# A change to a kernel

A Trainium2 kernel in raw Bass. Each change is traced through the code before it is run; then its result is given, and at the end why.

## The inputs

From the reference program:

~~~python
D_MODEL = 1024
BATCH = 1
SEQ = 512
DEPTH = 2
GRID_W = 64
CTX_LEN = 256
N_MIXERS = 3
DN_ALPHA = (2 * DEPTH) ** 0.25
DN_BETA = (8 * DEPTH) ** -0.25
LN_EPS = 1e-5
RK_HEAD = 64
RK_HEADS = D_MODEL // RK_HEAD
RK_DECAY_LORA = 64
RK_ICLR_LORA = 64
RK_GATE_LORA = 128
RK_DECAY_SCALE = math.exp(-0.5)
RK_GN_EPS = 64e-5
POOL_WINDOWS = (2, 4, 8, 16)
POOL_GROUP = D_MODEL // len(POOL_WINDOWS)
GDN_HEAD = 128
GDN_HEADS = D_MODEL // GDN_HEAD
GDN_CONV = 4
GDN_CHUNK = 64
GDN_NORM_EPS = 1e-6
GDN_IN = 4 * D_MODEL + 4 * GDN_HEADS
D_FF = 2816
N_EXPERTS = 8
TOP_K = 2
D_FF_EXPERT = 1408
N_RWKV_LAYERS = len(range(0, DEPTH, N_MIXERS))
N_POOL_LAYERS = len(range(1, DEPTH, N_MIXERS))
N_GDN_LAYERS = len(range(2, DEPTH, N_MIXERS))
N_DENSE_LAYERS = len(range(0, DEPTH, 2))
N_MOE_LAYERS = len(range(1, DEPTH, 2))
DEPTH_2 = 1
HEAD_DIM = 64
MIX_WIDTH = D_MODEL
WIDTH_A = MIX_WIDTH // 2
WIDTH_B = MIX_WIDTH - WIDTH_A
N_HEADS_A = WIDTH_A // HEAD_DIM
CONV_WIDTH = 3
def setup_inputs(seed=0):
    out = dict(first_inputs(seed))
    for name, value in second_inputs(seed + 1).items():
        if name != "x":
            out[name + "_2"] = value
    return out
def setup_inputs(seed=0):
    import zlib
    import numpy as np
    out = dict(_drawn_inputs(seed))
    spreads = {}
    factors = {'ctx': 5.675,
     'c_ctx': 5.844,
     'rk_w1': 3.408,
     'rk_w2': 3.507,
     'rk_k_k': 6.218,
     'rk_lnx_g': 3.09,
     'rk_lnx_b': 8.0,
     'moe_router_b': 5.662,
     'norm1_g_2': 3.198,
     'q_norm_a_2': 8.0,
     'k_norm_a_2': 8.0,
     'q_norm_b_2': 8.0,
     'k_norm_b_2': 8.0,
     'lambda_q1_2': 3.799,
     'lambda_k1_2': 3.555,
     'lambda_q2_2': 4.277,
     'lambda_k2_2': 3.64,
     'conv_b_2': 5.056}
    for name, (base, spread) in spreads.items():
        noise = np.random.default_rng([zlib.crc32(name.encode()), seed]).standard_normal(out[name].shape)
        drawn = base * np.exp(spread * noise) if base else spread * noise
        out[name] = jnp.asarray(drawn.astype(out[name].dtype))
    for name, factor in factors.items():
        out[name] = (out[name] * factor).astype(out[name].dtype)
    return out
~~~

## The kernel

This version passes the check below. Parts that the changes do not touch are left out, as marked.

~~~python
from contextlib import ExitStack
import numpy as np
from concourse import mybir
from concourse.bass import AP, IndirectOffsetOnAxis, ds
F32 = mybir.dt.float32
I32 = mybir.dt.int32
F32R = mybir.dt.float32r
ALU = mybir.AluOpType
ACT = mybir.ActivationFunctionType
AX = mybir.AxisListType.X
P = 128
D = 1024
KT = D // P
SEQ = 512
CTX = 256
TOK = CTX + SEQ
# ... lines 17 to 20 left out
NE = 8
# ... lines 22 to 32 left out
GRID_W = 64
CH = 64
# ... lines 35 to 58 left out
    def __init__(self, sem, names, first=0):
        self.sem, self.names, self.next, self.first = sem, list(names), 0, first
        assert len(set(self.names)) == len(self.names)
    def at(self, name, it=0):
        return it * len(self.names) + self.names.index(name) + (1 + self.first)
# ... lines 64 to 67 left out
    def did(self, name):
        assert self.names[self.next % len(self.names)] == name, (name, self.names[self.next % len(self.names)])
        self.next += 1
        return self.sem, 1
class Ring:
    def __init__(self, nc, ctx):
# ... lines 74 to 79 left out
        self.split = [ctx.enter_context(nc.semaphore(f"w_split{s}")) for s in range(SLOTS)]
# ... lines 81 to 140 left out
        n, at, width = self.where(item)
        before = item - 2
# ... lines 143 to 151 left out
        n, at, width = self.where(item)
# ... lines 153 to 155 left out
    def up(self, pe, ps, n, hi, lo, entered=None):
# ... lines 157 to 193 left out
class Entry:
    def __init__(self, kernel, ctx, name, src, own, gamma, beta, layer, scale, shift, SQ, R, H, HH, HL):
        self.k, self.nc, self.src, self.own, self.SQ, self.R, self.H, self.HH, self.HL = kernel, kernel.nc, src, own, SQ, R, H, HH, HL
        self.gamma, self.beta, self.center = gamma, beta, beta is not None
        self.by, self.plus = (kernel.mod[:, layer, at:at + KT, 0] for at in (scale, shift))
        self.cols = kernel.sb(ctx, name + "_cols", 2, KT)
# ... lines 200 to 213 left out
        ps, src, SQ, mean = self.k.ps, self.src, self.SQ, self.k.con("mean")
# ... lines 215 to 229 left out
    def scalar(self, act, weights):
        S, dve_m, act_m = self.nc.scalar, self.dve_m, self.act_m
# ... lines 232 to 240 left out
        for k in range(KT):
            act.wait_ge(dve_m.sem, dve_m.at(f"n{k}"))
            S.activation(self.HH[:, k, :], self.own[:, k, :], ACT.Identity, bias=self.cols[:, 1, k:k + 1],
                         scale=self.cols[:, 0, k:k + 1]).then_inc(self.k.s_hi, 1)
            if k % 2:
                S.activation(self.H[:, k, :], self.own[:, k, :], ACT.Identity, bias=self.cols[:, 1, k:k + 1],
                             scale=self.cols[:, 0, k:k + 1]).then_inc(*act_m.did(f"h{k}"))
# ... lines 248 to 251 left out
    def vector(self, dve, weights):
        V, SQ, R, src, own, dve_m, act_m, ps = (self.nc.vector, self.SQ, self.R, self.src, self.own, self.dve_m, self.act_m, self.k.ps)
# ... lines 254 to 267 left out
        V.tensor_tensor(self.cols[:, 0, :], self.gamma, self.by, ALU.mult).then_inc(*dve_m.did("by"))
        if self.center:
            V.tensor_tensor(self.cols[:, 1, :], self.beta, self.by, ALU.mult).then_inc(*dve_m.did("scaled"))
            dve.wait_ge(dve_m.sem, dve_m.at("scaled"))
            V.tensor_tensor(self.cols[:, 1, :], self.cols[:, 1, :], self.plus, ALU.add).then_inc(*dve_m.did("plus"))
        else:
            V.tensor_copy(self.cols[:, 1, :], self.plus).then_inc(*dve_m.did("plus"))
# ... lines 275 to 287 left out
        for k in range(KT + 2):
            if k < KT:
                V.tensor_tensor(own[:, k, :], src[:, k, :], R[:, :], ALU.mult).then_inc(*dve_m.did(f"n{k}"))
# ... lines 291 to 309 left out
def project(pe, ring, ps, n, m_tiles, k_tiles, moving, width=BANK, between=None):
# ... lines 311 to 320 left out
class Kernel:
    def __init__(self, nc, A):
        self.nc, self.A = nc, A
        self.ctx = ExitStack()
        self.held = []
    def sb(self, ctx, name, *shape):
        return ctx.enter_context(self.nc.sbuf_tensor("sb_" + name, [P, *shape], F32))
# ... lines 328 to 337 left out
    def marks(self, name, names, first=0):
        return Marks(self.sem(name), names, first)
    def sem(self, name):
        sem = self.nc.alloc_semaphore(name=name)
# ... lines 342 to 359 left out
            self.cst = self.sb(ctx, "consts", KEPT)
# ... lines 361 to 363 left out
            self.ps = ctx.enter_context(nc.psum_tensor("ps", [P, 8, BANK], F32))
# ... lines 365 to 395 left out
    def opening(self, h, xx, xk, xv, xr, TW, TA, TG, s_wr):
        nc, A, ring, ps, mod = self.nc, self.A, self.ring, self.ps, self.mod
        S, V, G = nc.scalar, nc.vector, nc.gpsimd
        NR, NADA = KT // 2, 8
        R = SEQ // GRID_W
# ... lines 401 to 413 left out
        with ExitStack() as st:
            KV, row = self.sb(st, "kv", 2, 2, TOK), self.sb(st, "ada_row", 4, BANK)
            first = [ring.buf[s][:, 0:2048] for s in range(3)]
# ... lines 417 to 424 left out
            with nc.Block() as block:
                @block.sync
                def _(sp):
                    sp.dma_start(self.par[:, :], A["params"]).then_inc(s_par, 16)
                    for c in range(NADA):
                        sp.dma_start(first[c], A["w_ada"][c]).then_inc(s_in[c], 16)
                    sp.dma_start(self.cst[:, :], A["consts"][:, 0:KEPT]).then_inc(s_cst, 16)
                    sp.dma_start(h[:, :, 0:CTX], A["ctxT"]).then_inc(s_x, 16)
                    sp.dma_start(h[:, :, CTX:TOK], A["xT"]).then_inc(s_x, 16)
# ... lines 434 to 445 left out
                def _(pe):
# ... lines 447 to 474 left out
                    for i, (q, need, src) in enumerate((("w", "xw", xk), ("a", "xa", xv))):
                        for k in range(KT):
                            pe.wait_ge(dve_m.sem, dve_m.at(f"{need}{k}"))
                            lora(i, k, src, ((0, HALF), (HALF, TOK))).then_inc(*pe_m.did(f"{q}{k}"))
# ... lines 479 to 503 left out
                def _(act):
# ... lines 505 to 520 left out
                    for k in range(KT):
                        S.activation(xr[:, k, :], xx[:, k, CTX:TOK], ACT.Copy, scale=self.col("mu", 5 * 8 + k)).then_inc(s_gm, 1)
# ... lines 523 to 542 left out
                def _(pool):
# ... lines 544 to 554 left out
                    for k in range(4, KT):
                        to, back = (CTX + GRID_W, CTX) if k < 6 else (CTX, CTX + GRID_W)
                        n = SEQ - GRID_W
                        G.tensor_tensor(xx[:, k, to:to + n], h[:, k, back:back + n], h[:, k, to:to + n], ALU.subtract).then_inc(s_shp, 1)
# ... lines 559 to 569 left out
                def _(dve):
# ... lines 571 to 573 left out
                    V.tensor_tensor(mod[:, 0, 0:16, :], ps[:, 4, 0:32].rearrange("p (a b) -> p a b", b=2),
                                    self.col("adab", 0, 16).unsqueeze(2).broadcast_to([P, 16, 2]), ALU.add).then_inc(s_mod, 1)
# ... lines 576 to 586 left out
                    for k in range(4):
                        to, back = (slice(1, GRID_W), slice(0, GRID_W - 1)) if k < 2 else (slice(0, GRID_W - 1), slice(1, GRID_W))
# ... lines 589 to 596 left out
                    for name, mu, dst, free in (("xw", 1, xk, None), ("xa", 4, xv, None), ("xk", 2, xk, "w"), ("xv", 3, xv, "a")):
                        for k in range(KT):
# ... lines 599 to 603 left out
                            mix(mu, dst, k, 0).then_inc(*dve_m.did(f"{name}{k}"))
# ... lines 605 to 633 left out
                                                           op1=ALU.add).then_inc(s_acc, 1)
                    dve.wait_ge(s_mod, 4)
                    V.tensor_scalar(mod[:, 0, 32:40, 0], mod[:, 0, 32:40, 0], 1.0, None, ALU.add)
    def pairs(self, TW, TA, TG, YG, xr, s_wr):
# ... lines 638 to 644 stand in the diff
        OUT_CUTS = tuple((a, a + P) for a in range(0, SEQ, P))
        def lat(n):
            return n >= CCH
        def chunk_at(n, d):
            if d == 0:
# ... lines 650 to 658 left out
        def front(g):
            p, q = divmod(g, QUADS)
            return p, [4 * q + i for i in range(4)]
        def quad(g):
            p, cur = front(g) if g < NG else (None, [])
            pp, prev = front(g - 1) if g else (None, [])
            out = []
            for i in range(4):
                out += [(p, f"score{n}") for n in cur[i:i + 1]]
                out += [(pp, f"akv{n}") for n in prev[i:i + 1]]
                out += [(p, f"trans{n}") for n in cur[i:i + 1]]
            out += [(p, f"first{n}") for n in cur]
# ... lines 671 to 674 left out
            for lev in range(LAST + 1):
                for head in "XT":
                    for n in cur:
                        out.append((p, f"{head}{lev}.{n}"))
                        if turns and (head == "X" or n % 4):
                            out.append(turns.pop(0))
                        if head == "T" and lev < LAST:
                            turns.append((p, f"turn{lev}.{n}"))
                    if links:
                        out += links.pop(0)
            return out
        plan, turn = [], 0
        for x in main:
            if x in ("Gkq", "Pw1", "Pa0", "Pa1", "Pnorm", "Pg"):
                for n in range(turn, turn + 1 + (x in ("Pnorm", "Pg"))):
                    plan.append(("receptance", 0, n))
                turn = n + 1
            plan.append(("feature", 0, x))
        for p in range(N):
            rec = [x for q in range(QUADS) for x in quad(QUADS * p + q)]
            cut = main.index("Gin1") + 1
            ready = [("feature", p + 1, x) for x in main] if p + 1 < N else []
# ... lines 697 to 704 left out
            first, turn, stop = 4, len(quad(QUADS * p)), len(rec) - 12
            done = [0, 0]
            for i, x in enumerate(rec):
                for at, (side, lo, hi) in enumerate(((early, first, turn), (after, turn, stop))):
                    due = len(side) * min(max(i - lo, 0), hi - lo) // (hi - lo)
                    plan += side[done[at]:due]
                    done[at] = due
                plan.append(("rec", *x))
        plan += [("rec", *x) for x in quad(NG)] + [("output", N - 1, x) for x in outs]
        fronts = [x for kind, p, x in plan if kind == "rec" and p == 0 and x.rstrip("0123456789.") in FRONT]
        links = [x for kind, p, x in plan if kind == "rec" and p == 0 and x not in fronts]
        def following(names, table):
# ... lines 717 to 725 stand in the diff
        f_pe, f_act, f_dve, f_pool = (self.marks("feat_" + e, [x[1:] for x in feats if x[0] == c])
                                      for e, c in (("pe", "P"), ("act", "A"), ("dve", "D"), ("pool", "G")))
        o_pe, o_act, o_dve, o_pool = (self.marks("out_" + e, [x[1:] for x in outs if x[0] == c])
                                      for e, c in (("pe", "P"), ("act", "A"), ("dve", "D"), ("pool", "G")))
        s_scan, s_mask, s_omka, s_diag = self.sem("scan_in"), self.sem("masks_in"), self.sem("one_minus_ka"), self.sem("masks_with_diagonal")
        s_kw, s_v, s_r2 = ([self.sem(f"{q}_in{u}") for u in range(2)] for q in ("k_w", "v", "r"))
        s_r, s_re, s_rst = self.sem("r_summed"), self.sem("r_copied"), [self.sem(f"r_stored{i}") for i in range(4)]
        with ExitStack() as st:
            k2, r2, kq = self.sb(st, "k", 2, TOK), self.sb(st, "r", 2, SEQ), self.sb(st, "kq", TOK)
            kk, t1 = self.sb(st, "kk", TOK), self.sb(st, "t1", TOK)
            a, cs = self.sb(st, "a", 2, TOK), self.sb(st, "cs", 2, TOK)
            V2, BON, GT = self.sb(st, "v", 2, TOK), self.sb(st, "bon", 2, SEQ), self.sb(st, "g", 2, SEQ)
            SG, EX, PI = (self.sb(st, n, 2, 2, TOK) for n in ("sg", "ex", "Pi"))
# ... lines 739 to 751 stand in the diff
            def split(x):
                head = x.rstrip("0123456789.")
                rest = x[len(head):].split(".")
                return head, int(rest[-1]), int(rest[0])
            def place(p, n):
                return (QUADS * p + n // 4) % 2, n % 4
            def halves(x):
                return x.rearrange("p (a b) -> p a b", a=2)
            with nc.Block() as block:
                @block.sync
                def _(sp):
                    def block(name, hh, n):
                        return A["consts"][hh, CONST[name][0]:CONST[name][1]].rearrange("p (a n) -> p a n", n=P)[:, 0:n, hh]
                    def loads(p):
                        u, kv = p % 2, A["kv_rows"][p]
                        sp.dma_start(k2[:, u, :], kv[:, 0:TOK]).then_inc(s_kw[u], 16)
                        sp.dma_start(W2[:, u, :], A["w_pair"][p]).then_inc(s_kw[u], 16)
                        sp.dma_start(V2[:, u, :], kv[:, TOK:2 * TOK]).then_inc(s_v[u], 16)
# ... lines 770 to 773 left out
                    sp.dma_start(scan[:, :], A["consts"][:, CONST["scan"][0]:CONST["scan"][1]]).then_inc(s_scan, 16)
                    sp.wait_ge(s_r, 2)
                    sp.dma_start(ring.buf[2][:, 0:2 * KT * P], A["w_r"][3]).then_inc(s_wr[3], 16)
                    for hh in heads:
# ... lines 778 to 785 stand in the diff
                    for p in range(2, N):
                        sp.wait_ge(f_pool.sem, f_pool.at("coefin", p - 2))
                        sp.wait_ge(f_pe.sem, f_pe.at("g", p - 2))
                        sp.wait_ge(f_dve.sem, f_dve.at("bonus", p - 2))
                        sp.wait_ge(pe_f.sem, pe_f.at(f"trans{NCH - 1}", p - 2))
# ... lines 791 to 793 left out
                def _(pool):
                    def feature(x, p):
# ... lines 796 to 799 left out
                        def own(name):
# ... lines 801 to 806 left out
                        if x == "ex0":
                            pool.wait_ge(f_dve.sem, f_dve.at("scan0.2", p))
                            if p >= 2:
                                pool.wait_ge(pe_f.sem, pe_f.at(f"trans{NCH - 1}", p - 2))
# ... lines 811 to 867 left out
                    for kind, p, x in plan:
# ... lines 869 to 876 left out
                                output(x[1:], p).then_inc(*o_pool.did(x[1:]))
                            continue
                        head, n, lev = split(x)
                        s, i = place(p, n)
# ... lines 881 to 887 stand in the diff
                                            ALU.add).then_inc(*pool_f.did(f"I{n}"))
                            pool.wait_ge(pool_f.sem, pool_f.at(f"I{n}", p))
                            G.tensor_tensor(TB[:, s, i, :, 1, :], M, mT[:, :, :],
                                            ALU.mult).then_inc(*pool_f.did(f"firstT{n}"))
                @block.tensor
                def _(pe):
                    def feature(x, p):
# ... lines 895 to 898 left out
                        def both(lhsT, src):
                            for b in range(2):
                                last = pe.matmul(ps[:, 6 + b, 0:H6], lhsT, src[:, b * H6:(b + 1) * H6], start=True, stop=True)
                            return last
                        if x == "w0":
# ... lines 904 to 907 left out
                            return both(W[:, 0:P], TW)
# ... lines 909 to 943 left out
                    for kind, p, x in plan:
# ... lines 945 to 963 left out
                        head, n, lev = split(x)
                        if head in ("first", "turn"):
                            continue
                        s, i = place(p, n)
                        u = p % 2
                        M, tr, tb, at_, x2 = LK[:, s, i], TR[:, s, i], TB[:, s, i], AT[:, i], Xs[:, i]
                        FA, FB, FK, FR, v = EX[:, u], SG[:, u], PI[:, u], FR2[:, u], V2[:, u, :]
                        ident = self.con("id")
                        def at(d):
                            return slice(chunk_at(n, d), chunk_at(n, d) + CH)
                        if head == "score":
                            if n == 0:
                                pe.wait_ge(f_pool.sem, f_pool.at("K", p))
                                pe.wait_ge(s_re, KT)
                            if n == CCH:
                                pe.wait_ge(f_pool.sem, f_pool.at("R", p))
                            if n >= 4:
                                pe.wait_ge(act_f.sem, act_f.at(f"t{LAST}.{n - 4}", p))
                            elif p:
                                pe.wait_ge(act_f.sem, act_f.at(f"t{LAST}.{n + 8}", p - 1))
                            for d in range(2):
                                for o, w in ((0, FB), (2, FK)):
                                    for half in range(1 + lat(n)):
                                        for hh in heads:
                                            to = 256 * d + (o + half) * CH
                                            src = FR[hh, d, chunk_at(n, d) - CTX:chunk_at(n, d) - CTX + CH] if half else FA[hh, d, at(d)]
                                            last = pe.matmul(ps[hh, i, to:to + CH], w[hh, d, at(d)], src, start=True, stop=True)
                        elif head == "trans":
                            if n == 0:
                                pe.wait_ge(s_v[u], 16 * (p // 2 + 1))
                            if n:
                                pe.wait_ge(act_f.sem, act_f.at(f"tr{n - 1}", p))
                            elif p:
                                pe.wait_ge(act_f.sem, act_f.at(f"tr{NCH - 1}", p - 1))
# ... lines 998 to 1001 left out
                            for d in range(2):
                                for o, src in enumerate((FA[:, d, at(d)], FK[:, d, at(d)], v[:, at(d)], FB[:, d, at(d)])):
                                    for hh in heads:
# ... lines 1005 to 1018 stand in the diff
                                pe.wait_ge(dve_f.sem, dve_f.at(f"turn{lev - 1}.{n}", p))
# ... lines 1020 to 1029 stand in the diff
                                pe.wait_ge(act_c.sem, act_c.at(f"akv{n - 1}", p))
                            elif n:
                                pe.wait_ge(dve_c.sem, dve_c.at(f"z{n - 1}", p))
                            elif p:
                                pe.wait_ge(act_c.sem, act_c.at(f"U{NCH - 1}", p - 1))
                            for d in range(2):
                                for hh in heads:
                                    pe.matmul(ps[hh, 5, d * CH:(d + 1) * CH], M[hh, d, 2, :], tr[hh, d, 2, :], start=True, stop=True)
                            for d in range(2):
                                for hh in heads:
                                    last = pe.matmul(ps[hh, 5, P + d * CH:P + (d + 1) * CH], tr[hh, d, 0, :], tb[hh, d, 1, :],
                                                     start=True, stop=True)
                        elif head == "U":
# ... lines 1043 to 1045 left out
                            for d in range(2):
                                to = 2 * P + d * CH
                                for hh in heads:
                                    last = pe.matmul(ps[hh, 5, to:to + CH], tb[hh, d, 1, :], at_[hh, 0, d, :], start=True, stop=(n == 0))
                                if n:
                                    for hh in heads:
                                        last = pe.matmul(ps[hh, 5, to:to + CH], at_[hh, 1, d, :], Zb[hh, n % 2, d, :],
                                                         start=False, stop=True)
                        elif head == "Z":
                            pe.wait_ge(act_c.sem, act_c.at(f"U{n}", p))
                            for d in range(2):
                                to = 3 * P + d * CH
# ... lines 1058 to 1064 left out
                        elif head == "Y":
                            pe.wait_ge(act_c.sem, act_c.at(f"U{n}", p))
                            if n < 8:
                                pe.wait_ge(act_f.sem, act_f.at(f"tr{(n | 3) + 4}", p))
                            elif p + 1 < N:
                                pe.wait_ge(act_f.sem, act_f.at(f"tr{(n | 3) - 8}", p + 1))
                            if n > CCH:
                                pe.wait_ge(act_c.sem, act_c.at(f"Y{n - 1}", p))
                            for d in range(2):
                                to = d * CH
# ... lines 1075 to 1081 left out
                        last.then_inc(*(pe_f if head in FRONT else pe_c).did(x))
                @block.scalar
                def _(act):
                    def feature(x, p):
# ... lines 1086 to 1088 left out
                        if x in ("w0", "w1", "a0", "a1"):
                            pe(x)
                            d = int(x[1])
                            if x == "w0" and p >= 2:
                                act.wait_ge(pe_f.sem, pe_f.at(f"trans{NCH - 1}", p - 2))
                            if x == "a0" and p:
                                act.wait_ge(f_pool.sem, f_pool.at("kds", p - 1))
                            dst = SG[:, u, d, :] if x[0] == "w" else a[:, d, :]
# ... lines 1097 to 1105 left out
                                act.wait_ge(f_pool.sem, f_pool.at("A", p - 1))
# ... lines 1107 to 1144 left out
                    for kind, p, x in plan:
# ... lines 1146 to 1160 left out
                            continue
                        head, n, lev = split(x)
                        s, i = place(p, n)
                        if head == "trans":
# ... lines 1165 to 1173 stand in the diff
                            S.activation(AT[:, i].rearrange("p a d n -> p (a d n)"), ps[:, 5, 0:256],
                                         ACT.Copy).then_inc(*act_c.did(x))
                        elif head == "U":
                            act.wait_ge(pe_c.sem, pe_c.at(x, p))
                            S.activation(Us[:, :, :].rearrange("p d n -> p (d n)"), ps[:, 5, 256:384], ACT.Copy,
                                         scale=-1.0).then_inc(*act_c.did(x))
                        elif head == "Y":
# ... lines 1181 to 1183 left out
                            to, step = chunk_at(n, 0) - CTX, SEQ + chunk_at(n, 1) - chunk_at(n, 0)
                            y = Y[:, 0, to:to + CH]
                            dst = AP(y.tensor, y.offset, [y.ap[0], (step, 2), (1, CH)])
                            S.activation(dst, ps[:, 4, 0:P].rearrange("p (d n) -> p d n", d=2),
                                         ACT.Copy).then_inc(*act_c.did(x))
                @block.vector
                def _(dve):
# ... lines 1191 to 1225 left out
                    for kind, p, x in plan:
# ... lines 1227 to 1235 left out
                            continue
                        head, n, lev = split(x)
                        s, i = place(p, n)
# ... lines 1239 to 1250 stand in the diff
                            V.tensor_tensor(LK[:, s, i, :, ::by, :], ps[:, i, :].rearrange("p (d o n) -> p d o n", d=2, o=4)[:, :, ::by, :],
                                            mC[:, :, ::by, :], ALU.mult).then_inc(*dve_f.did(f"LK{n}"))
                        elif head == "first":
# ... lines 1254 to 1265 stand in the diff
                            step = NCH + (chunk_at(n, 1) - chunk_at(n, 0)) // CH
                            V.tensor_tensor(Zb[:, (n + 1) % 2, :, :], ps[:, 5, 3 * P:4 * P].rearrange("p (d n) -> p d n", d=2),
                                            AP(end.tensor, end.offset, [end.ap[0], (step, 2), (0, CH)]),
                                            ALU.mult).then_inc(*dve_c.did(f"z{n}"))
    def residual(self, name, src, n, m_tiles, k_tiles, moving, layer, gate, alpha, load_x=None, parts=False):
        with ExitStack() as st:
            split = None
            if parts:
                split = Split(self.nc, st, self.ring, name, m_tiles * k_tiles * P)
                split.whole = [moving(k) for k in range(k_tiles)]
                split.x_hi, split.x_lo = (st.enter_context(self.nc.sbuf_tensor(f"sb_{name}_{q}", [P, k_tiles, SEQ], F32R))
# ... lines 1277 to 1283 left out
    def residual_block(self, name, src, n, m_tiles, k_tiles, moving, layer, gate, alpha, load_x, split):
        nc, ring, ps, X = self.nc, self.ring, self.ps, self.X
        T = X if alpha is None else self.T
        V = nc.vector
# ... lines 1288 to 1290 left out
        with nc.Block() as block:
            @block.sync
            def _(sp):
                if load_x is not None:
                    sp.dma_start(X[:, :, :], load_x).then_inc(s_x, 16)
# ... lines 1296 to 1304 left out
            def _(act):
# ... lines 1306 to 1311 left out
                if alpha is not None:
                    nc.scalar.activation(T[:, :, :], X[:, :, :], ACT.Copy, scale=alpha).then_inc(s_a, 1)
# ... lines 1314 to 1339 left out
    def norm(self, name, src, gamma, beta, layer, scale, shift, center=True):
        nc, ps, X, H, mod = self.nc, self.ps, self.X, self.H, self.mod
        V, S = nc.vector, nc.scalar
        tiles = range(KT)
# ... lines 1344 to 1350 left out
        with ExitStack() as st:
            SQ, R = self.sb(st, name + "sq", KT, SEQ), self.sb(st, name + "r", SEQ)
            gs = self.sb(st, name + "gs", KT)
            with nc.Block() as block:
# ... lines 1355 to 1390 left out
                def _(dve):
# ... lines 1392 to 1411 left out
                    for k in tiles:
                        dst = src if center else H
                        V.tensor_tensor(dst[:, k, :], src[:, k, :], R[:, :], ALU.mult).then_inc(*dve_m.did(f"n{k}"))
# ... lines 1415 to 1424 left out
    def ffn(self):
        nc, A, ring, ps, H, X, mod = self.nc, self.A, self.ring, self.ps, self.H, self.X, self.mod
        S, V = nc.scalar, nc.vector
# ... lines 1428 to 1434 left out
        with ExitStack() as st:
# ... lines 1436 to 1482 left out
            with nc.Block() as block:
# ... lines 1484 to 1518 left out
                def _(act):
                    enter.scalar(act, lambda: flow.leading(act, 0))
                    for s, trip, c in steps(FT):
# ... lines 1522 to 1524 left out
                        if c == 12:
                            act.wait_ge(enter.act_m.sem, enter.act_m.at(f"x{KT - 1}"))
                            S.activation(X[:, :, :], X[:, :, :], ACT.Copy, scale=ALPHA).then_inc(s_scaled, 1)
# ... lines 1528 to 1574 left out
        self.T = self.right(self.t, "t_again")
        self.norm("ln01", X, self.col("lng", 8, 8), self.col("lnb", 8, 8), 1, 8, 0)
    def pool(self):
        nc, ring, ps, X, T, H = self.nc, self.ring, self.ps, self.X, self.T, self.H
        V = nc.vector
        R, WIDE = SEQ // GRID_W, GRID_W + 2 * PADW
# ... lines 1581 to 1583 left out
        with ExitStack() as st:
            pads = [self.sb(st, f"pad{i}", KT, R, WIDE) for i in range(2)]
            gps = self.sb(st, "gps", KT)
            with nc.Block() as block:
# ... lines 1588 to 1591 left out
                def _(act):
                    nc.scalar.activation(T[:, :, :], X[:, :, :], ACT.Copy, scale=ALPHA).then_inc(s_a, 1)
# ... lines 1594 to 1657 left out
    def spread(self):
        nc, A, ps, H = self.nc, self.A, self.ps, self.H
        V, S = nc.vector, nc.scalar
# ... lines 1661 to 1669 left out
        with ExitStack() as st:
            L = self.sb(st, "logit", TT, NE)
            cmp, eq = self.sb(st, "cmp", TT, NE, NE), self.sb(st, "eqs", TT, NE, NE)
            rank, E, Z, mx, first, second, sel, row, tmp = (
# ... lines 1674 to 1676 left out
            rw, rb, low = self.sb(st, "rw", KT * NE), self.sb(st, "rb", NE), self.sb(st, "low", NE * NE)
            before, steps = self.sb(st, "before", P), self.sb(st, "steps", 4 + ITEMS)
# ... lines 1679 to 1681 left out
            with nc.Block() as block:
                @block.sync
                def _(sp):
                    sp.dma_start(rw[:, :], A["w_router"]).then_inc(s_w, 16)
                    sp.dma_start(rb[:, :], A["router_b"].broadcast_to([P, NE])).then_inc(s_w, 16)
                    sp.dma_start(low[:, :], A["tie_mask"].broadcast_to([P, NE * NE])).then_inc(s_w, 16)
                    sp.dma_start(before[:, :], A["before"]).then_inc(s_w, 16)
                    sp.dma_start(steps[:, :], A["steps"].broadcast_to([P, 4 + ITEMS])).then_inc(s_w, 16)
# ... lines 1690 to 1726 left out
                def _(dve):
# ... lines 1728 to 1731 left out
                    V.tensor_tensor(L[:, :, :], ps[:, 6, 0:TT * NE].rearrange("p (t e) -> p t e", e=NE),
                                    rb[:, :].unsqueeze(1).broadcast_to([P, TT, NE]), ALU.add).then_inc(*dve_m.did("lg"))
                    mine("lg")
                    other = L[:, :, :].unsqueeze(2).broadcast_to(full)
                    own = L[:, :, :].unsqueeze(3).broadcast_to(full)
                    V.tensor_tensor(cmp[:, :, :, :], other, own, ALU.is_gt).then_inc(*dve_m.did("gt"))
                    V.tensor_tensor(eq[:, :, :, :], other, own, ALU.is_equal).then_inc(*dve_m.did("eq"))
# ... lines 1739 to 1746 left out
                    V.tensor_scalar(first[:, :, :], rank[:, :, :], 0.5, None, ALU.is_lt).then_inc(*dve_m.did("first"))
                    V.tensor_scalar(sel[:, :, :], rank[:, :, :], 1.5, None, ALU.is_lt).then_inc(*dve_m.did("sel"))
                    mine("sel")
                    V.tensor_tensor(second[:, :, :], sel[:, :, :], first[:, :, :], ALU.subtract).then_inc(
# ... lines 1751 to 1762 left out
                    V.tensor_tensor(E[:, :, :], E[:, :, :], mx[:, :, 1:2].broadcast_to([P, TT, NE]), ALU.mult).then_inc(
                        *dve_m.did("gate"))
                    mine("gate")
                    V.tensor_tensor(tmp[:, :, :], E[:, :, :], first[:, :, :], ALU.mult).then_inc(*dve_m.did("ga0"))
# ... lines 1767 to 1775 left out
                    V.tensor_tensor(c4[:, :, :], cnt[:, :].unsqueeze(2).broadcast_to([P, NE, 4]),
                                    steps[:, 0:4].unsqueeze(1).broadcast_to([P, NE, 4]), ALU.is_gt).then_inc(
# ... lines 1778 to 1824 left out
        nc, A, ring, ps = self.nc, self.A, self.ring, self.ps
        V, S = nc.vector, nc.scalar
# ... lines 1827 to 2045 left out
    def collect(self):
        nc, A, ps, T, X = self.nc, self.A, self.ps, self.T, self.X
        V, S = nc.vector, nc.scalar
# ... lines 2049 to 2086 left out
    def attention(self):
        nc, A, ring, ps, X, T, H, mod = self.nc, self.A, self.ring, self.ps, self.X, self.T, self.H, self.mod
        V, S = nc.vector, nc.scalar
        with ExitStack() as st:
            NORM = self.before("qkv_squares", KT + 1, SEQ)
            QK = self.sb(st, "qk", 16, SEQ)
            VV = self.sb(st, "vv", 2, TT, BANK)
            lam = self.sb(st, "lamv", 8)
            self.qkv(QK, VV, lam, NORM)
            O = self.B0
# ... lines 2097 to 2105 left out
    def qkv(self, QK, VV, lam, NORM):
        nc, A, ring, ps, H = self.nc, self.A, self.ring, self.ps, self.H
        V, S = nc.vector, nc.scalar
# ... lines 2109 to 2119 left out
        self.T, self.B0 = self.right(self.t, "t_more"), self.right(self.b, "b0_more")
        with ExitStack() as st:
            SQ, R = H, self.sb(st, "qk_r", SEQ)
# ... lines 2123 to 2274 left out
    def heads(self, QK, VV, lam, O):
        nc, ps = self.nc, self.ps
        V, S, G = nc.vector, nc.scalar, nc.gpsimd
        GW = SEQ + (TT - 1) * P
        units = [(t, kind, q) for t in range(TT) for kind in (1, 0) for q in range(TT)]
        U, HUGE = len(units), 3.0e38
# ... lines 2281 to 2305 left out
        with ExitStack() as st:
# ... lines 2307 to 2313 left out
            PR, ON, R = self.sb(st, "pr", 6, SEQ), self.sb(st, "on", 2, SEQ), self.sb(st, "on_r", SEQ)
            low, sums, inv = (self.sb(st, n, U, 2) for n in ("score_low", "exp_sums", "exp_inverse"))
            heads = (slice(0, 64), slice(64, P))
# ... lines 2317 to 2483 left out
    def convffn(self):
        nc, A, ring, ps, X, H, mod = self.nc, self.A, self.ring, self.ps, self.X, self.H, self.mod
        V, S = nc.vector, nc.scalar
# ... lines 2487 to 2606 left out
def _constants():
# ... lines 2608 to 2612 left out
    same = (i[:, None] // CH) == (i[None, :] // CH)
# ... lines 2614 to 2624 left out
    for m in LEVELS:
        low = same & (a // (2 * m) == b // (2 * m)) & (a % (2 * m) >= m) & (b % (2 * m) < m)
# ... lines 2627 to 2634 left out
def _layout(z):
# ... lines 2636 to 2691 left out
    head = 2 * np.arange(16)[:, None] + np.arange(P)[None] // CH
# ... lines 2693 to 2726 left out
    A = {n: nc.dram_tensor(n, a.shape, mybir.dt.from_np(a.dtype), kind="ExternalInput").ap()
         for n, a in arrays.items()}
# ... lines 2729 to 2734 left out
~~~

## The check

Each version is built for the chip and then run in the instruction-level simulator with its race detector on. The run must end, and the outputs must be finite and agree with the reference within bounds. A version can fail by a data race, a semaphore race, a deadlock, NaN or inf, wrong values, a read of memory that it has not written, or a refusal by the build. The simulator fills memory that was never written with NaN and refuses most reads of bytes that still belong to an earlier tile.

## Change 1, to the kernel above

~~~diff
--- before.py
+++ after.py
@@ -638,7 +638,7 @@
         nc, A, ring, ps = self.nc, self.A, self.ring, self.ps
         V, S, G = nc.vector, nc.scalar, nc.gpsimd
         N, QUADS = KT, NCH // 4
-        NG, LAST, H6, MASKS = N * QUADS, 4, TOK // 2, 12
+        NG, LAST, H6, MASKS, SUB = N * QUADS, 4, TOK // 2, 22, 32
         FRONT = ("score", "trans", "first", "X", "T", "turn")
         SC_CUTS = ((0, 256), (256, 512), (512, 768))
         REC_CUTS = tuple((a, a + P) for a in range(0, TOK, P))
@@ -717,9 +717,11 @@
             return [y + x[len(x.rstrip("0123456789.")):] for x in names for y in table.get(x.rstrip("0123456789."), ())]
         pe_f = self.marks("front_pe", [x for x in fronts if x.rstrip("0123456789.") in ("score", "trans", "X", "T")])
         pe_c = self.marks("chain_pe", links)
-        act_f = self.marks("front_act", following(fronts, {"trans": ["tr"], "T": ["t"]}))
+        act_f = self.marks("front_act", [x for x in following(fronts, {"trans": ["tr"], "T": ["t"]}) if not x.startswith(f"t{LAST - 1}.")])
         act_c = self.marks("chain_act", following(links, {"akv": ["akv"], "U": ["U"], "Y": ["Y"]}))
-        dve_f = self.marks("front_dve", following(fronts, {"score": ["LK"], "first": ["first"], "X": ["x"], "turn": ["turn"]}))
+        dve_f = self.marks("front_dve", [x for x in following(fronts, {"score": ["LK"], "first": ["first"], "X": ["x"], "turn": ["turn"],
+                                                               "T": ["wide"]})
+                                         if not x.startswith("wide") or x.startswith(f"wide{LAST - 1}.")])
         dve_c = self.marks("chain_dve", [f"z{x[1:]}" for x in links if x[0] == "Z"])
         pool_f = self.marks("front_pool", following(fronts, {"score": ["I", "firstT"]}))
         feats = main + late
@@ -739,13 +741,17 @@
             FR2, PE2, OMKA = self.sb(st, "FR", 2, 2, SEQ), self.sb(st, "pend", 2, 2, NCH), self.sb(st, "omka", N)
             Y, YS, W2 = self.sb(st, "Y", 2, SEQ), self.sb(st, "ysum", 2, SEQ), self.sb(st, "w_pair", 2, 5 * P)
             Zb, Us = self.sb(st, "Z", 2, 2, CH), self.sb(st, "Us", 2, CH)
-            mC, mL, mT = self.sb(st, "mask_score", 2, 4, CH), self.sb(st, "mask_level", 6, 2, CH), self.sb(st, "mask_turned", 2, CH)
+            mC, mL, mT = self.sb(st, "mask_score", 2, 4, CH), self.sb(st, "mask_level", LAST, 2, SUB), self.sb(st, "mask_turned", 2, CH)
+            id1, own_half = self.sb(st, "id_sub", SUB), self.sb(st, "own_half", 2)
             RB = self.sb(st, "r_rows", 4, SEQ)
             id2, scan = self.sb(st, "id_twice", CH), self.sb(st, "scan_steps", TOK)
-            TB, AT, Xs = self.sb(st, "tb", 2, 4, 2, 2, CH), self.sb(st, "at", 4, 2, 2, CH), self.sb(st, "xs", 4, 2, CH)
+            TB, AT, Xs = self.sb(st, "tb", 2, 4, 2, 2, CH), self.sb(st, "at", 4, 2, 2, CH), self.sb(st, "xs", 4, 2, SUB)
             LK = ring.all[:, 0:8 * 512].rearrange("p (s i d o n) -> p s i d o n", s=2, i=4, d=2, o=4)
             TR = ring.all[:, 8 * 512:16 * 512].rearrange("p (s i d o n) -> p s i d o n", s=2, i=4, d=2, o=4)
             heads = (slice(0, CH), slice(CH, P))
+            subs = [slice(g * SUB, (g + 1) * SUB) for g in range(4)]
+            low, high = slice(0, SUB), slice(SUB, CH)
+            homes = (low, high, low, high)
             pair0 = COLS["pair"][0]
             def par(i, p):
                 return self.par[:, pair0 + 9 * p + i:pair0 + 9 * p + i + 1]
@@ -778,8 +784,13 @@
                         for o in (0, 2):
                             for d in range(2):
                                 sp.dma_start(mC[hh, d, o:o + 2, :], block("mK", hh, 4)[:, 2 * d:2 * d + 2, :]).then_inc(s_mask, 16)
-                        sp.dma_start(mL[hh, :, :, :].rearrange("p l d n -> p (l d) n"), block("mL", hh, 12)).then_inc(s_mask, 16)
+                        for d in range(2):
+                            sp.dma_start(mT[hh, d, :], block("mL", hh, 2)[:, 1 - d, :]).then_inc(s_mask, 16)
                         sp.dma_start(id2[hh, :], A["consts"][hh, hh]).then_inc(s_mask, 16)
+                    for g in subs:
+                        sp.dma_start(mL[g, :, :, :].rearrange("p l d n -> p (l d) n"),
+                                     block("mL", g, 2 * LAST + 2)[:, 2:2 * LAST + 2, :]).then_inc(s_mask, 16)
+                        sp.dma_start(id1[g, :], A["consts"][g, g]).then_inc(s_mask, 16)
                     r_load(0)
                     loads(1)
                     r_load(1)
@@ -881,7 +892,7 @@
                         u = p % 2
                         if head == "score":
                             if p == 0 and n == 0:
-                                pool.wait_ge(s_diag, 2)
+                                pool.wait_ge(s_diag, 1)
                             pool.wait_ge(dve_f.sem, dve_f.at(f"LK{n}", p))
                             M = LK[:, s, i, :, 0, :]
                             G.tensor_tensor(M, M, id2[:, :].unsqueeze(1).broadcast_to([P, 2, CH]),
@@ -1005,14 +1016,21 @@
                                         to = 256 * d + o * CH
                                         last = pe.matmul(ps[hh, 4, to:to + CH], src[hh], ident[hh, hh], start=True, stop=True)
                         elif head == "X":
-                            if lev:
+                            if lev == LAST:
+                                pe.wait_ge(dve_f.sem, dve_f.at(f"wide{lev - 1}.{n}", p))
+                            elif lev:
                                 pe.wait_ge(act_f.sem, act_f.at(f"t{lev - 1}.{n}", p))
                             else:
                                 pe.wait_ge(dve_f.sem, dve_f.at(f"first{n}", p))
                             for d in range(2):
-                                for hh in heads:
-                                    last = pe.matmul(ps[hh, i, d * CH:(d + 1) * CH], M[hh, d, 0, :], tb[hh, d, 0, :],
-                                                     start=True, stop=True)
+                                for g in range(4):
+                                    cols = low if 0 < lev < LAST else homes[g]
+                                    if lev < LAST:
+                                        last = pe.matmul(ps[subs[g], i, d * SUB:(d + 1) * SUB], M[subs[g], d, 0, homes[g]],
+                                                         tb[subs[g], d, 0, cols], start=True, stop=True)
+                                    elif g % 2 == d:
+                                        last = pe.matmul(ps[subs[g ^ 1], i, 0:SUB], M[subs[g], d, 0, homes[g ^ 1]],
+                                                         tb[subs[g], d, 0, cols], start=True, stop=True)
                         elif head == "T":
                             pe.wait_ge(dve_f.sem, dve_f.at(f"x{lev}.{n}", p))
                             if lev:
@@ -1020,10 +1038,14 @@
                             else:
                                 pe.wait_ge(pool_f.sem, pool_f.at(f"firstT{n}", p))
                             for d in range(2):
-                                to = 256 + d * CH
-                                for hh in heads:
-                                    w, src = (tb[hh, d, 1, :], x2[hh, d, :]) if lev < LAST else (x2[hh, d, :], tb[hh, d, 1, :])
-                                    last = pe.matmul(ps[hh, i, to:to + CH], w, src, start=True, stop=True)
+                                to = 256 + d * SUB
+                                for g in range(4):
+                                    own, cols = subs[g], low if 0 < lev < LAST else homes[g]
+                                    if lev < LAST:
+                                        last = pe.matmul(ps[own, i, to:to + SUB], tb[own, d, 1, cols], x2[own, d, :], start=True, stop=True)
+                                    elif g % 2 != d:
+                                        pe.matmul(ps[subs[g ^ 1], i, to:to + SUB], x2[own, 0, :], tb[own, d, 1, cols], start=True, stop=True)
+                                        last = pe.matmul(ps[own, i, to:to + SUB], tb[own, d, 0, cols], ident[own, own], start=True, stop=True)
                         elif head == "akv":
                             pe.wait_ge(act_f.sem, act_f.at(f"t{LAST}.{n}", p))
                             if n % 4:
@@ -1165,9 +1187,13 @@
                             act.wait_ge(pe_f.sem, pe_f.at(x, p))
                             S.activation(TR[:, s, i].rearrange("p d o n -> p (d o n)"), ps[:, 4, :],
                                          ACT.Copy).then_inc(*act_f.did(f"tr{n}"))
-                        elif head == "T":
+                        elif head == "T" and lev != LAST - 1:
                             act.wait_ge(pe_f.sem, pe_f.at(x, p))
-                            S.activation(TB[:, s, i, :, int(lev == LAST), :], ps[:, i, 256:384].rearrange("p (d n) -> p d n", d=2),
+                            dst = TB[:, s, i, :, 0, low]
+                            if lev == LAST:
+                                across = TB[:, s, i, 0, 1, high]
+                                dst = AP(across.tensor, across.offset, [across.ap[0], (CH + SUB, 2), (1, SUB)])
+                            S.activation(dst, ps[:, i, 256:256 + CH].rearrange("p (d n) -> p d n", d=2),
                                          ACT.Copy).then_inc(*act_f.did("t" + x[1:]))
                         elif head == "akv":
                             act.wait_ge(pe_c.sem, pe_c.at(x, p))
@@ -1239,12 +1265,14 @@
                         u = p % 2
                         if head == "score" and p == 0 and n == 0:
                             dve.wait_ge(s_mask, MASKS * 16)
+                            V.tensor_tensor(mT[:, :, :], mT[:, :, :], id2[:, :].unsqueeze(1).broadcast_to([P, 2, CH]),
+                                            ALU.add).then_inc(s_diag, 1)
                             V.tensor_tensor(mL[:, :, :, :].rearrange("p l d n -> p (l d) n"), mL[:, :, :, :].rearrange("p l d n -> p (l d) n"),
-                                            id2[:, :].unsqueeze(1).broadcast_to([P, 12, CH]), ALU.add).then_inc(s_diag, 1)
-                            dve.wait_ge(s_diag, 1)
-                            for d in range(2):
-                                last = V.tensor_copy(mT[:, d, :], mL[:, 0, 1 - d, :])
-                            last.then_inc(s_diag, 1)
+                                            id1[:, :].unsqueeze(1).broadcast_to([P, 2 * LAST, SUB]), ALU.add).then_inc(s_diag, 1)
+                            for g in range(4):
+                                V.memset(own_half[subs[g], g % 2:g % 2 + 1], 1.0).then_inc(s_diag, 1)
+                                V.memset(own_half[subs[g], 1 - g % 2:2 - g % 2], 0.0).then_inc(s_diag, 1)
+                            dve.wait_ge(s_diag, 10)
                         if head == "score":
                             dve.wait_ge(pe_f.sem, pe_f.at(x, p))
                             by = 1 if lat(n) else 2
@@ -1254,12 +1282,27 @@
                             dve.wait_ge(pool_f.sem, pool_f.at(f"firstT{n}", p))
                             V.transpose(TB[:, s, i, :, 0, :], TB[:, s, i, :, 1, :]).then_inc(*dve_f.did(x))
                         elif head == "turn":
-                            dve.wait_ge(act_f.sem, act_f.at(f"t{lev}.{n}", p))
-                            V.transpose(TB[:, s, i, :, 1, :], TB[:, s, i, :, 0, :]).then_inc(*dve_f.did(x))
+                            cols = low
+                            if lev == LAST - 1:
+                                dve.wait_ge(dve_f.sem, dve_f.at(f"wide{lev}.{n}", p))
+                                cols = slice(0, CH)
+                            else:
+                                dve.wait_ge(act_f.sem, act_f.at(f"t{lev}.{n}", p))
+                            V.transpose(TB[:, s, i, :, 1, cols], TB[:, s, i, :, 0, cols]).then_inc(*dve_f.did(x))
                         elif head == "X":
                             dve.wait_ge(pe_f.sem, pe_f.at(x, p))
-                            V.tensor_tensor(Xs[:, i], ps[:, i, 0:P].rearrange("p (d n) -> p d n", d=2), mL[:, lev + 1, :, :],
-                                            ALU.mult).then_inc(*dve_f.did("x" + x[1:]))
+                            if lev == LAST:
+                                V.tensor_scalar(Xs[:, i, 0, :], ps[:, i, 0:SUB], -1.0, None, ALU.mult).then_inc(*dve_f.did("x" + x[1:]))
+                            else:
+                                V.tensor_tensor(Xs[:, i], ps[:, i, 0:CH].rearrange("p (d n) -> p d n", d=2), mL[:, lev, :, :],
+                                                ALU.mult).then_inc(*dve_f.did("x" + x[1:]))
+                        elif head == "T" and lev == LAST - 1:
+                            dve.wait_ge(pe_f.sem, pe_f.at(x, p))
+                            both, to = ps[:, i, 256:256 + CH], own_half[:, 0:2]
+                            V.tensor_tensor(TB[:, s, i, :, 0, :].rearrange("p d (h n) -> p d h n", h=2),
+                                            AP(both.tensor, both.offset, [both.ap[0], (SUB, 2), (0, 2), (1, SUB)]),
+                                            AP(to.tensor, to.offset, [to.ap[0], (0, 2), (1, 2), (0, SUB)]),
+                                            ALU.mult).then_inc(*dve_f.did(f"wide{lev}.{n}"))
                         elif head == "Z":
                             dve.wait_ge(pe_c.sem, pe_c.at(x, p))
                             end = PE2[:, u, 0, chunk_at(n, 0) // CH:chunk_at(n, 0) // CH + 1]
~~~

### Trace

1. Hunks in order.
- Constants: `MASKS` 12 to 22, new `SUB` = 32.
- Marks: `act_f` loses `t3.n`, `dve_f` gains `wide3.n`.
- Tiles: `mL` becomes [P,4,2,32], `Xs` [P,4,2,32]; new `id1`, `own_half`, `subs`, `homes`.
- Sync queue: `mT` loaded by DMA; `mL` and `id1` loaded per 32 partitions, on `s_mask`.
- Pool: the `s_diag` wait goes from 2 to 1.
- PE "X" and "T": 32×32 matmuls into bank `i`; at `LAST` some go to quadrant `g ^ 1`.
- ACT "T": skips lev 3; new destinations in `TB`.
- DVE: new setup, `turn` columns, negation at `LAST`, new `wide` step.

2. `s_mask` count. Per head: 4 `mC`, 2 `mT`, 1 `id2` = 7, so 14 for two heads. The `subs` loop adds 4×2 = 8. The total of 22 meets `dve.wait_ge(s_mask, MASKS * 16)` = 352, the full count. The old count of 2×(4+1+1) = 12 agrees with the old constant.

3. Can a wrong increment meet `pool.wait_ge(s_diag, 1)`? All ten increments (2 adds, 8 memsets) come from DVE, and the `mT` add is first. The Trainium skill's page "PSUM — Partial Sum Buffer" calls the VectorE queue strict FIFO, which is issue order, so one engine supplies the count. Pool then waits on `LK0`, which DVE issues behind `dve.wait_ge(s_diag, 10)`, so `mT` has landed before `firstT0` reads it. The same wait of 10 covers the `mL` and `own_half` reads. The removed `dve.wait_ge(s_diag, 1)` guarded the removed copies and the later `mL` reads, which the wait of 10 now covers.

4. Marks. For each n, DVE does LK, first, x0..x4, turn0..turn3 and `wide3`, each in plan order, which is the order `following` lists. ACT skips `lev == LAST - 1` and falls through the other `elif` heads without a `did`. PE X at lev 1..3 waits on `t0`..`t2`, which all exist. X4 waits on `wide3`. `t4` remains for `score` and `akv`. Each new wait names an item earlier in the plan: `wide3.n` sits at `T3.n`, ahead of `turn3.n` and `X4.n`. No cycle forms.

5. First writers in `TB`. `firstT` writes `[:, :, 1, :]` and `first` writes `[:, :, 0, :]`, all 64 columns. At lev 0, `cols` = `homes[g]`, the diagonal 32-blocks; the DVE transpose works on 32×32 blocks, so those are right. `t0` writes `[d, 0, low]` on all partitions and `turn0` writes `[d, 1, low]`. Levels 1 to 3 read `low`. `wide3` fills all 64 columns of slot 0: the block at `homes[g]`, zero elsewhere through `own_half`. `turn3` does the same for slot 1. `Xs[:, i, 0, :]` at lev 4 is written before T4 reads it.

6. Overwrites of `TB`. `t0` follows `T0`, after `x0`, after `X0`, which read slot 0. `wide3.n` overwrites slot 0, which `turn2.n` read on DVE; `T3.n` waited `turn2.n` and `wide3` waits `T3.n`. `turn3` overwrites slot 1, read by `T3`, behind `wide3`. `t4` writes slot 1 after `T4`, which waited `turn3`. Each chain runs through semaphores.

7. PSUM reads against written bytes.
- X at lev 0..3 writes columns 0:32 and 32:64 on four quadrants; DVE reads `0:CH`.
- X4: d=0 has g=0,2 writing `subs[1]`, `subs[3]`; d=1 has g=1,3 writing `subs[0]`, `subs[2]`. Columns 0:32 are full.
- T at lev 0..3 fills 256:320.
- T4, d=0: g=1,3 write `subs[0]`,`subs[1]` and `subs[2]`,`subs[3]` at 256:288; d=1 does likewise at 288:320.
Every byte read has a writer. All are `start=True, stop=True`, so cleared bits cost no sum.

8. The `t4` destination. Element offsets within `TB[:, s, i]` are d·128 + o·64. `across` starts at 64+32 = 96; the step of 96 gives 192, which is d=1, o=1, `low`. So d=0 fills `high` and d=1 fills `low`. Check for d=0, head 0: rows 0:32 get the cross term at `high`; rows 32:64 get `tb[own,0,0,high]`ᵀ, the diagonal block that `turn3` had put there. With A, B the blocks in slot 0 and S = M[0:32, 32:64]: X4 gives SᵀA on `subs[1]`, negated; T4 gives −AᵀS·Bᵀ, the off-diagonal block of the inverse of an upper block-triangular matrix with diagonal inverses Aᵀ, Bᵀ. This is consistent if the old level-5 mask was −1 on that block; the mask lines of `_constants` are left out. `mL[:, lev]` now holds blocks 2·lev+2 and on, equal to the old `lev + 1`.

9. Cross-engine use of bank `i`. PE X writes after the read `t{lev-1}` or `wide3`; DVE reads after X; PE T writes after `x`; ACT or DVE reads after T. `score` waits `t4` of n−4. The order is kept.

10. Two PE writes into one bank × quadrant from different row tiles? The page "TensorE: Matmul & The Clock Gate" says the row tile comes from the operands' start partition, the column tile from the output's, and that matmuls in distinct row groups run concurrently, a few ns apart.
- Lev 0..3: tile (g, g). Quadrant g is written only by row tile g.
- X4: tiles (0,1), (2,3), (1,0), (3,2). Each quadrant has one writer.
- T4, d=0: g=1 issues row tile 1 into quadrant 0, then row tile 1 into quadrant 1; g=3 issues row tile 3 into quadrants 2 and 3.
- T4, d=1: g=0 issues `ps[subs[1], i, 288:320]` from row tile 0, then `ps[subs[0], i, 288:320]` from row tile 0; g=2 writes quadrants 3 and 2 from row tile 2.
So quadrants 0 and 1 of bank `i` get row tile 1 (columns 256:288) and then row tile 0 (288:320); quadrants 2 and 3 get row tile 3, immediately followed two to four instructions later by row tile 2. No wait stands inside the `for d` loop. The PSUM page states that two TensorE writes from different row tiles of one tiling mode into one bank × quadrant raise the collision, and that disjoint columns do not avoid it. In the old code each head's row tile wrote only its own partitions, so this pairing is new. It occurs first at `T4.0`, p=0, bank 0, and at every n.

11. Operand legality. Start partitions are 0, 32, 64, 96, all among those allowed for tile positions. The memsets start on quadrant edges. `wide` has one PSUM input and a four-dimension pattern. `mL` and `Xs` shrink, so space falls.

12. Weighing. Counts, marks, first writers and values close in steps 2 to 9. The fault is the unsynchronised pair of row tiles per quadrant in T4, present in the instruction stream on every schedule and met in the first quad. A refusal of the partition-96 tiles by the build has no support in the printed lines, and wrong values from an unseen mask rank lower. The forecast is a PSUM bank conflict between TensorE writes.

Verdict before the run: it fails with a data race (chance of passing: 33 in 100).

### Result

The version failed with a data race.

~~~text
PsumBankConflict: PSUM bank conflict (core 0): PE WRITE(ps) and the earlier PE WRITE(ps) both use PSUM bank 0, partitions 32-63, and nothing orders them: the earlier instruction is PE instruction #832 and engine PE is only synchronized with PE instructions through #818. PSUM collision: two Tensor Engine matmuls from different row tiles (stationary operands at SBUF partitions 32 and 0, tiling mode 32x32) write the same PSUM bank quadrant (partitions 32-63 and 32-63) without ordering. The PE array runs different row tiles of one tiling mode concurrently; on trn2 this is NRT error 1004 (PSUM_COLLISION) at 4 or more fp32 columns per matmul and silently wrong sums at 1-2 columns.
Prior Instruction I-2328 :  PE Matmult out=[dt.float32@ps_set+131328:[[4096, 32], [1, 32]]] in=[dt.float32@sb_consts_set+28704:[[896, 32], [1, 32]], dt.float32@sb_tb_set+65568:[[2048, 32], [1, 32]]] start_tensor_calc=True stop_tensor_calc=True tile_size=(32, 32) tile_position=(32, 32) 
Current Instruction I-2331 :  PE Matmult out=[dt.float32@ps_set+131360:[[4096, 32], [1, 32]]] in=[dt.float32@sb_tb_set+192:[[2048, 32], [1, 32]], dt.float32@sb_xs_set:[[256, 32], [1, 32]]] start_tensor_calc=True stop_tensor_calc=True tile_size=(32, 32) tile_position=(0, 32) 
~~~

## Trying a fix

Step 10 found this fault. `ps+131328`, position (32, 32), is the `d` = 0 copy from row tile 1; `ps+131360`, position (0, 32), is the `d` = 1 cross term from row tile 0, and #832 lies past #818. A repair must supply a completion wait between the two halves of `T4`.

~~~diff
--- before.py
+++ after.py
@@ -716,5 +716,6 @@
         def following(names, table):
             return [y + x[len(x.rstrip("0123456789.")):] for x in names for y in table.get(x.rstrip("0123456789."), ())]
-        pe_f = self.marks("front_pe", [x for x in fronts if x.rstrip("0123456789.") in ("score", "trans", "X", "T")])
+        pe_f = self.marks("front_pe", [y for x in fronts if x.rstrip("0123456789.") in ("score", "trans", "X", "T")
+                                       for y in (("half" + x[1:], x) if x.startswith(f"T{LAST}.") else (x,))])
         pe_c = self.marks("chain_pe", links)
         act_f = self.marks("front_act", [x for x in following(fronts, {"trans": ["tr"], "T": ["t"]}) if not x.startswith(f"t{LAST - 1}.")])
@@ -1040,4 +1041,7 @@
                             for d in range(2):
                                 to = 256 + d * SUB
+                                if lev == LAST and d:
+                                    last.then_inc(*pe_f.did("half" + x[1:]))
+                                    pe.wait_ge(pe_f.sem, pe_f.at("half" + x[1:], p))
                                 for g in range(4):
                                     own, cols = subs[g], low if 0 < lev < LAST else homes[g]
~~~

The last `d` = 0 matmul carries the new mark, and PE waits for it before any `d` = 1 matmul, so both row tiles of every quadrant are ordered, for every n and p. `X4` has one writer per quadrant and lies behind `wide3`; `T4` lies behind `x4`. The mark stands directly before `T4.n`, so lookups by name follow. The remaining risk is a later race or wrong values that the early stop hid, above all the unseen level masks. Chance of passing: 79 in 100.

The patched version passed the check.

The pass confirms that a completion wait between the halves of `T4` orders the row tiles in this simulator; the patched version was not run on a chip. It cures the fault: the mark sits on the last `d` = 0 matmul, and the earlier ones complete before it. It gives up the overlap of the two halves. The try's "must" is too strict: by the PSUM page, writing one half into a different bank would also keep the row tiles apart. The pass also bears out the level masks that the forecast doubted. The check found nothing else to mend.

## Why change 1 failed

The rule comes from the Trainium skill's page "PSUM — Partial Sum Buffer", and the message agrees with it: TensorE writes from different row tiles of one tiling mode into one bank × quadrant need a wait or an explicit drain between them. The old code wrote `ps[hh, ...]` from operands on `hh`, so each quadrant had one row tile and queue order was enough.

By the PSUM page a chip would raise error 1004 at 32 columns when the writes overlap (not run).

The trace in hindsight. The forecast of the trace was right, and step 10 decided it.

Step 10 holds one false count: "two to four instructions later". Row tile 2 follows row tile 3 three matmuls later on quadrant 3 and five later on quadrant 2. Its "disjoint columns do not avoid it" stretches the PSUM page, which states that for two engines; the message confirms it for row tiles.

Step 8 rested on left-out mask lines. The patched version keeps those masks, the `s_diag` wait of 1 and the partition-96 tiles, which settles the doubts of steps 8 and 12 for the simulator and the build only.

To carry over. When a change makes matmuls use row tiles smaller than the full array, as the 32×32 tiles that write `subs[g ^ 1]` do here, list per bank × quadrant the row tiles that write it with no completion wait between them. Two row tiles of one tiling mode there can collide even on disjoint columns.
